# A change to a kernel

A Trainium2 kernel in Tile. Each change is traced through the code before it is run; then its result is given, and at the end why.

## The inputs

From the reference program:

~~~python
D_MODEL = 1024
BATCH = 1
SEQ = 1024
DEPTH = 1
DEC_BATCH = 1
DEC_SEQ = 32
PAST_LEN = 512
CHUNK = 64
RET_HEADS = 4
RET_DK = 128
RET_DV = 128
SB_HEADS = 8
SB_DH = 64
SB_BLOCK = 128
MIX_WIDTH = RET_HEADS * RET_DV + SB_HEADS * SB_DH
N_MEM = 256
MEM_HEADS = 4
MEM_DH = D_MODEL // MEM_HEADS
D_FF = 2816
CONV_W = 3
ROPE_BASE = 10000.0
LN_EPS = 1e-5
RMS_EPS = 1e-6
DN_ALPHA = (2.0 * DEPTH) ** 0.25
DN_BETA = (8.0 * DEPTH) ** -0.25
IN_SIZES = (RET_HEADS * RET_DK, RET_HEADS * RET_DK, RET_HEADS * RET_DV, RET_HEADS * RET_DV,
            SB_HEADS * SB_DH, SB_HEADS * SB_DH, SB_HEADS * SB_DH)
IN_WIDTH = sum(IN_SIZES)
IN_SPLITS = tuple(int(s) for s in np.cumsum(IN_SIZES)[:-1])
kernel_name = "retention_stickbreaking_hybrid_stream_step"
_first_inputs = setup_inputs
_narrow_inputs = setup_inputs
~~~

## The kernel

This version passes the check below. Parts that the changes do not touch are left out, as marked.

~~~python
import math
from contextlib import ExitStack
import numpy as np
import concourse.bass as bass
import concourse.tile as tile
from concourse import mybir
from concourse._compat import with_exitstack
F32 = mybir.dt.float32
F32R = mybir.dt.float32r
AF = mybir.ActivationFunctionType
ALU = mybir.AluOpType
PSUM = bass.MemoryType.PSUM
D = 1024
KT = 8
NP = 1024
NS = 32
NT = NP + NS
NCH = 3
CWS = (384, 384, 288)
CO = (0, 384, 768)
RH = 4
SBH = 8
SDH = 64
PAST = 512
NMEM = 256
MH = 4
MDH = 256
DFF = 2816
NF = DFF // 128
LN_EPS = 1e-5
RMS_EPS = 1e-6
ALPHA = 2.0 ** 0.25
C_COS, C_SIN, C_QD, C_KD, C_MASK, C_INV, C_VAL, C_ID = 0, 576, 1152, 1156, 1160, 1288, 1320, 1352
C_W = 1480
GAMMA = [1.0 - 2.0 ** (-5.0 - h) for h in range(RH)]
# ... lines 36 to 58 left out
def trunk(ctx: ExitStack, tc: tile.TileContext, I, O):
    nc = tc.nc
    ET = ctx.enter_context
    dma = nc.sync.dma_start
    dma_out = nc.sync.dma_start
    def pool(name, space=None, side=None):
        kw = {"space": space} if space is not None else {}
        if side:
            kw["side"] = side
        return tc.tile_pool(name=name, bufs=1, reuse_waits="tile", **kw)
    dr = ET(tc.tile_pool(name="dr", bufs=1, space=bass.MemoryType.DRAM))
    qT_s = dr.tile([512, NT], F32, name="qT_s")
    mix_s = dr.tile([8, 128, KT, 128], F32, name="mix_s")
    mixs_s = dr.tile([128, KT, NS], F32, name="mixs_s")
    o_s = dr.tile([8, 128, KT, 128], F32, name="o_s")
    os_s = dr.tile([128, KT, NS], F32, name="os_s")
    x1_s = dr.tile([NT, D], F32, name="x1_s")
    x2_s = dr.tile([NT, D], F32, name="x2_s")
    cpool = ET(tc.tile_pool(name="cpool", bufs=1))
    wp = ET(tc.tile_pool(name="wp", bufs=9))
    rawp = ET(tc.tile_pool(name="rawp", bufs=4))
    xa = ET(tc.tile_pool(name="xa", bufs=1))
    ident = cpool.tile([128, 128], F32, name="ident")
    mhalf = cpool.tile([128, 1], F32, name="mhalf")
    nc.gpsimd.memset(mhalf, -0.5)
    def raw_tile(shape, name):
        return rawp.tile(shape, F32, name=name, tag="raw")
    def split(raw, hi, lo):
        nc.scalar.copy(hi, raw)
        nc.vector.tensor_tensor(out=lo, in0=raw, in1=hi.bitcast(F32), op=ALU.subtract)
    def load_w(src, shape, name):
        raw = raw_tile(shape, "r" + name)
        dma(out=raw, in_=src)
        hi = wp.tile(shape, F32R, name=name + "h", tag="w")
        lo = wp.tile(shape, F32R, name=name + "l", tag="w")
        split(raw, hi, lo)
        return hi, lo
    def rsqrt(out, var, eps):
        nc.gpsimd.tensor_scalar(out=out, in0=var, scalar1=eps, scalar2=None, op0=ALU.add)
        nc.gpsimd.tensor_tensor(out=out, in0=out, in1=mhalf[:out.shape[0]], op=ALU.pow)
    def mm(out, lhsT, rhs, start, stop):
        nc.tensor.matmul(out, lhsT, rhs, start=start, stop=stop)
    def activations(name):
        return [xa.tile([128, KT, 2, w], F32R, name=f"{name}{c}", tag=f"xc{c}") for c, w in enumerate(CWS)]
    def weave(main, side):
        tm, ts = sum(c for c, _ in main), sum(c for c, _ in side)
        side, dm, ds = list(side), 0.0, 0.0
        for c, f in main:
            f()
            dm += c
            while side and ds + 0.5 * side[0][0] <= dm / tm * ts:
                ds += side[0][0]
                side.pop(0)[1]()
        for _, f in side:
            f()
    PARTS = ((0, 3), (3, 6), (6, 8))
    def feat_chunk(acc, wh, wl, X, ks=(0, KT)):
        for k in range(*ks):
            xh, xl = X(k)
            mm(acc, wh[:, k], xh, k == 0, False)
            mm(acc, wh[:, k], xl, False, False)
            mm(acc, wl[:, k], xh, False, k == KT - 1)
    def chunk_of(XC, c):
        return lambda k: (XC[c][:, k, 0], XC[c][:, k, 1])
    def fold_sample(out, acc):
        nc.scalar.copy(out, acc[32:64, :out.shape[1]])
        nc.vector.tensor_tensor(out=out, in0=acc[0:32, :out.shape[1]], in1=out, op=ALU.add)
    PSM = ExitStack()
    ps = PSM.enter_context(pool("ps", PSUM))
    RP = ExitStack()
    rp_ = RP.enter_context(pool("rp", side="right"))
    SBP = ExitStack()
    sb = SBP.enter_context(pool("sb"))
    def acc_tile():
        return ps.tile([128, 512], F32, name="acc", tag="acc", bufs=2)
    def tr_tile():
        return ps.tile([128, 512], F32, name="tr", tag="tr", bufs=2)
    XC = activations("x")
    def load_x(c):
        for j in range(4):
            raw = raw_tile([128, 2, CWS[c]], f"rx{c}_{j}")
            dma(out=raw, in_=I[f"xT{c}"][:, 2 * j:2 * j + 2])
            split(raw, XC[c][:, 2 * j:2 * j + 2, 0], XC[c][:, 2 * j:2 * j + 2, 1])
    def qk_chunk(m, w, c):
        st = {}
        def part(p):
            if p == 0:
                st["acc"] = acc_tile()
            acc = st["acc"]
            feat_chunk(acc[:, :CWS[c]], w[m][0], w[m][1], chunk_of(XC, c), PARTS[p])
            if p == 2:
                ev = rp_.tile([128, 512], F32, name="ev", tag="ev", bufs=2)
                nc.scalar.copy(ev[:, :CWS[c]], acc[:, :CWS[c]])
                dst = qT_s if m < 4 else O["kT"]
                dma_out(out=dst[128 * (m % 4):128 * (m % 4) + 128, CO[c]:CO[c] + CWS[c]], in_=ev[:, :CWS[c]])
        return [(len(range(*PARTS[p])) * 3 * CWS[c] * 0.00042, lambda p=p: part(p)) for p in range(3)]
    first = {}
    first[0] = load_w(I["wqk"][0], [128, KT, 128], "wqk0")
    load_x(0)
    first[4] = load_w(I["wqk"][4], [128, KT, 128], "wqk4")
    first[1] = load_w(I["wqk"][1], [128, KT, 128], "wqk1")
    load_x(1)
    first[5] = load_w(I["wqk"][5], [128, KT, 128], "wqk5")
# ... lines 162 to 166 left out
    cst = rp_.tile([128, C_ID], F32, name="cst")
    dma(out=cst, in_=I["consts"][:, 0:C_ID])
    dma(out=ident, in_=I["consts"][:, C_ID:C_ID + 128])
    xs = rp_.tile([128, KT, 64], F32R, name="xs")
    nc.gpsimd.tensor_copy(out=xs.rearrange("p k (a b) -> p k a b", a=2), in_=XC[2][:, :, :, 256:288].bitcast(F32))
    def token_tile(acc, W, t, ks=(0, KT)):
        for k in range(*ks):
            wh, wl = (x[:, k % 2] for x in W[k // 2])
            if t < 8:
                xc, sl = XC[t // 3], slice(128 * (t % 3), 128 * (t % 3) + 128)
                mm(acc, xc[:, k, 0, sl], wh, k == 0, False)
                mm(acc, xc[:, k, 0, sl], wl, False, False)
                mm(acc, xc[:, k, 1, sl], wh, False, k == KT - 1)
            else:
                mm(acc[:64], xs[:, k], wh, k == 0, False)
                mm(acc[:64], xs[:, k], wl, False, k == KT - 1)
    Wv = [load_w(I["wv"][u], [128, 2, 512], f"wv{u}") for u in range(4)]
    for t in range(9):
        acc = acc_tile()
        token_tile(acc, Wv, t)
        n = 128 if t < 8 else NS
        ev = rp_.tile([128, 512], F32, name="ev", tag="ev", bufs=2)
# ... lines 189 to 193 left out
    def retention_weights(h):
        return [load_w(I["wret"][h, u], [128, 2, 512], f"wr{h}_{u}") for u in range(4)]
    RW, RS = {}, {}
    def retention_tile(h, t):
        n = 128 if t < 8 else NS
        st = {}
        def load():
            if t == 0:
                RW[h] = retention_weights(h)
        def part(p):
            if p == 0:
                st["acc"] = acc_tile()
            token_tile(st["acc"], RW[h], t, PARTS[p])
        def post():
            if t < 8:
                src = st["acc"]
            else:
                src = rp_.tile([128, 512], F32, name="ev", tag="ev", bufs=2)
# ... lines 212 to 214 left out
            ra = rp_.tile([128, 2, 2, 64], F32, name="ra", tag="ra", bufs=2)
            rb = rp_.tile([128, 2, 2, 64], F32, name="rb", tag="rb", bufs=1)
# ... lines 217 to 223 left out
            sg = rp_.tile([128, 128], F32, name="sg", tag="sg", bufs=2)
            nc.scalar.activation(sg[:n], src[:n, 384:512], AF.Sigmoid)
            vr = rp_.tile([128, 128], F32, name="vr", tag="vr", bufs=2)
# ... lines 227 to 232 left out
        def turn():
            tr = tr_tile()
            nc.tensor.transpose(tr[:, 0:n], st["q"], ident[:n, :n])
            nc.tensor.transpose(tr[:, 128:128 + n], st["k"], ident[:n, :n])
            qk = rp_.tile([128, 2, 128], F32, name="qk", tag="qk", bufs=2)
            nc.scalar.copy(qk[:, :, :n], tr[:, 0:256].rearrange("p (a b) -> p a b", a=2)[:, :, :n])
            st.update(qT=qk[:, 0, :n], kT=qk[:, 1, :n])
        def scores():
            rp = ps.tile([128, 512], F32, name="rps", tag="rps", bufs=1)
            mm(rp[:n, 0:n], st["kT"], st["qT"], True, True)
            sm = rp_.tile([128, 128], F32, name="sm", tag="sm", bufs=1)
            nc.vector.tensor_tensor(out=sm[:n, :n], in0=rp[:n, 0:n], in1=cst[:n, C_MASK:C_MASK + n], op=ALU.mult)
            st.update(rp=rp, sm=sm)
        def mix():
            if t == 0:
                S = None
            elif t < 8:
                S = RS[h]
            else:
                S = rp_.tile([128, 128], F32, name="S", tag="S", bufs=3)
# ... lines 253 to 258 left out
            sq = rp_.tile([128, 128], F32, name="sq", tag="sq", bufs=1)
            ss = rp_.tile([128, 1], F32, name="ss", tag="ss", bufs=2)
# ... lines 261 to 263 left out
            S_new = rp_.tile([128, 128], F32, name="S", tag="S", bufs=3)
# ... lines 265 to 275 left out
        def store():
            tr2 = tr_tile()
            nc.tensor.transpose(tr2[:, 0:n], st["sg"][:n], ident[:n, :n])
            ro = rp_.tile([128, 128], F32, name="ro", tag="ro", bufs=2)
            nc.scalar.copy(ro[:, :n], tr2[:, 0:n])
            dma_out(out=mix_s[t, :, h] if t < 8 else mixs_s[:, h], in_=ro[:, :n])
        return dict(load=load, part=part, post=post, turn=turn, scores=scores, mix=mix, store=store, n=n)
    def retention_steps(tiles):
        T = [retention_tile(h, t) for h, t in tiles]
        N = len(T)
# ... lines 286 to 312 left out
    def z_tile():
        return ps.tile([128, 512], F32, name="z", tag="z", bufs=2)
    def pv_tile():
        return ps.tile([128, 512], F32, name="pv", tag="pv", bufs=1)
    def fold_o(pv, e, w):
        ot = sb.tile([128, 256], F32, name="ot", tag="ot", bufs=2)
        sl = slice(64 * e, 64 * e + 64)
        nc.scalar.copy(ot[sl, :w], pv[64:128, :w])
        nc.vector.tensor_tensor(out=ot[sl, :w], in0=pv[0:64, :w], in1=ot[sl, :w], op=ALU.add)
        return ot[sl, :w]
    def dup_load(raw, src):
        dma(out=raw[0:64], in_=src)
        dma(out=raw[64:128], in_=src)
    def stick_head(hd):
        m, e = hd // 2, hd % 2
        rows = slice(64 * hd, 64 * hd + 64)
        H, F, AT = {}, {}, {}
        def prepare():
# ... lines 331 to 336 left out
            q = sb.tile([128, NP], F32R, name="sq_", tag="sbq", bufs=2)
            nc.scalar.copy(q, qr)
            nc.vector.tensor_tensor(out=q[64:128], in0=qr[64:128], in1=q[64:128].bitcast(F32), op=ALU.subtract)
            kh = sb.tile([128, 1088], F32R, name="kh", tag="kst", bufs=3)
            kl = sb.tile([128, 1088], F32R, name="kl", tag="kst", bufs=3)
            split(kr, kh[:, :NP], kl[:, :NP])
            v = sb.tile([128, 10, 128], F32R, name="v", tag="sbv", bufs=2)
            split(vr, v[:, 0:8, 0:64], v[:, 0:8, 64:128])
            H.update(q=q, kh=kh, kl=kl, v=v)
        def score(i):
# ... lines 347 to 350 left out
            f = sb.tile([128, NP], F32, name="f", tag="f", bufs=2)
            b = sb.tile([128, NP], F32, name="b", tag="b", bufs=2)
# ... lines 353 to 369 left out
        def turn(i, g):
            half = i % 2
            if half == 0 and g == 0:
                for gg in range((i + 5) // 4):
                    AT[gg] = tuple(sb.tile([128, 4, 256], F32R, name=x, tag="at", bufs=4) for x in ("ath", "atl"))
                jz = i + 1
                for x in AT[jz // 4]:
                    nc.gpsimd.memset(x[:, jz % 4, 0:128].bitcast(F32), 0.0)
            j0, j1 = 4 * g, min(4 * g + 4, i + 1)
            tr = tr_tile()
            for j in range(j0, j1):
                nc.tensor.transpose(tr[:, 128 * (j - j0):128 * (j - j0) + 128], F[i][:, 128 * j:128 * j + 128], ident)
            src = tr[:, :128 * (j1 - j0)].rearrange("p (a b) -> p a b", b=128)
            ah, al = AT[g]
            dsl = slice(128 * half, 128 * half + 128)
            split(src, ah[:, 0:j1 - j0, dsl], al[:, 0:j1 - j0, dsl])
        def value(i):
            pv = pv_tile()
            for j in range(i + 1):
                ah, al = AT[j // 4]
                mm(pv[:, :256], H["v"][:, j], ah[:, j % 4], j == 0, False)
                mm(pv[:, :256], H["v"][:, j], al[:, j % 4], False, j == i)
            o = fold_o(pv, e, 256)
            dma_out(out=mix_s[i - 1:i + 1, 64 * e:64 * e + 64, 4 + m].rearrange("t p c -> p t c"),
                    in_=o.rearrange("p (t c) -> p t c", t=2))
# ... lines 395 to 401 left out
    NK = PAST + NS
    def stick_sample(m):
        H = {}
        def prepare():
# ... lines 406 to 410 left out
            qr = sb.tile([128, 2, NS], F32, name="qrs", tag="qrs", bufs=1)
# ... lines 412 to 416 left out
            kh = sb.tile([128, 2, NK], F32R, name="kh", tag="kst", bufs=3)
            kl = sb.tile([128, 2, NK], F32R, name="kl", tag="kst", bufs=3)
            split(kr, kh, kl)
            v = sb.tile([128, 5, 2, 128], F32R, name="v", tag="sbv", bufs=2)
            split(vr[:, 0:4], v[:, 0:4, :, 0:64], v[:, 0:4, :, 64:128])
            split(vr[:NS, 4], v[:NS, 4, :, 0:64], v[:NS, 4, :, 64:128])
            q = sb.tile([128, 2, 64], F32R, name="qs", tag="qs", bufs=1)
# ... lines 424 to 429 left out
        def score():
            q, kh, kl = H["q"], H["kh"], H["kl"]
            f = sb.tile([128, NP], F32, name="f", tag="f", bufs=2)
            b = sb.tile([128, NP], F32, name="b", tag="b", bufs=2)
# ... lines 434 to 446 left out
        def turn():
            b = H["b"]
            tr = tr_tile()
            ah = sb.tile([128, 5, 64], F32R, name="ath", tag="at", bufs=4)
            al = sb.tile([128, 5, 64], F32R, name="atl", tag="at", bufs=4)
            for j in range(5):
                cw = 128 if j < 4 else NS
                nc.tensor.transpose(tr[:cw, 64 * j:64 * j + 64], b[:64, 128 * j:128 * j + cw], ident[:64, :64])
            split(tr[:, 0:256].rearrange("p (a b) -> p a b", b=64), ah[:, 0:4], al[:, 0:4])
            split(tr[:NS, 256:320], ah[:NS, 4], al[:NS, 4])
            H.update(ah=ah, al=al)
        def value():
            v, ah, al = H["v"], H["ah"], H["al"]
            for e in range(2):
                pv = pv_tile()
                for j in range(5):
                    n = 128 if j < 4 else NS
                    mm(pv[:, :NS], v[:n, j, e], ah[:n, j, 32 * e:32 * e + 32], j == 0, False)
                    mm(pv[:, :NS], v[:n, j, e], al[:n, j, 32 * e:32 * e + 32], False, j == 4)
                o = fold_o(pv, e, NS)
                dma_out(out=mixs_s[64 * e:64 * e + 64, 4 + m], in_=o)
        return (2.0, prepare), [((2.5, score), [(2.0, turn), (2.0, value)])]
    def stick_steps():
# ... lines 470 to 473 left out
        pending = []
        for n, (_, blocks) in enumerate(jobs):
            for i, (score, rest) in enumerate(blocks):
                out.append(score)
                out += pending
                pending = rest
                if i == max(0, len(blocks) - 4) and n + 1 < len(jobs):
                    out.append(jobs[n + 1][0])
        return out + pending
    QW = {}
    def load_qk(m):
        QW[m] = load_w(I["wqk"][m], [128, KT, 128], f"wqk{m}")
    main = []
    for m in (2, 6, 3, 7):
        main.append((0.01, lambda m=m: load_qk(m)))
        for c in range(NCH):
            main += qk_chunk(m, QW, c)
    ret = retention_steps([(h, t) for h in range(RH) for t in range(9)])
    NEND = 3 * 31
    weave(main + ret[:NEND], stick_steps())
    SBP.close()
    a8 = ET(tc.tile_pool(name="a8", bufs=8, reuse_waits="tile"))
    def load_wo(src, name, n_w=0):
        W = []
        for k in range(KT):
            if k >= KT - n_w:
                W.append(load_w(src[128 * k:128 * k + 128], [128, D], f"{name}{k}"))
                continue
            raw = raw_tile([128, D], f"r{name}{k}")
            dma(out=raw, in_=src[128 * k:128 * k + 128])
            w = a8.tile([128, 2, D], F32R, name=f"{name}{k}", tag="a8")
            split(raw, w[:, 0], w[:, 1])
            W.append((w[:, 0], w[:, 1]))
        return W
    WO = load_wo(I["wo"], "wo")
    for _, f in ret[NEND:]:
# ... lines 510 to 512 left out
    def layer_norm(p, r, n, g, b, out, g_eng=None, b_eng=None):
        st = p.tile([128, 2, 6], F32, name="st", tag="st", bufs=3)
        for s in range(2):
            nc.vector.bn_stats(out=st[:n, s], in_=r[:n, 512 * s:512 * s + 512])
        mv = p.tile([128, 2], F32, name="mv", tag="mv", bufs=3)
        nc.vector.bn_aggr(out=mv[:n], in_=st[:n])
        rs = p.tile([128, 2], F32, name="rs", tag="rs", bufs=3)
        rsqrt(rs[:n, 0:1], mv[:n, 1:2], LN_EPS)
        nc.vector.scalar_tensor_tensor(out=rs[:n, 1:2], in0=mv[:n, 0:1], scalar=-1.0, in1=rs[:n, 0:1],
                                       op0=ALU.mult, op1=ALU.mult)
        nc.scalar.activation(r[:n], r[:n], AF.Identity, scale=rs[:n, 0:1], bias=rs[:n, 1:2])
        (g_eng or nc.vector).tensor_tensor(out=r[:n], in0=r[:n], in1=g[:n], op=ALU.mult)
        (b_eng or nc.vector).tensor_tensor(out=out[:n], in0=r[:n], in1=b[:n], op=ALU.add)
    def load_gb(t, i):
        for j, nm in enumerate(("g", "b")):
            dma(out=t[:, j], in_=I[f"ln{i}_{nm}"].partition_broadcast(128))
        return t[:, 0], t[:, 1]
    def out_proj(p, psp, W, src, src_s, resid, lni, XT, x_out, m_slot):
        g, b = load_gb(p.tile([128, 2, D], F32, name="gb"), lni)
        for t in range(9):
            n = 128 if t < 8 else NS
            rows = slice(128 * t, 128 * t + n)
            mr = raw_tile([128, KT, n], f"mr{lni}_{t}")
            dma(out=mr, in_=src[t] if t < 8 else src_s)
            xr = raw_tile([128, D], f"xr{lni}_{t}")
            dma(out=xr[:n], in_=resid[rows])
            mh, ml, both = m_slot(n)
            split(mr, mh, ml)
            r = p.tile([128, D], F32, name="r", tag="r", bufs=3)
            for s in range(2):
                cs = slice(512 * s, 512 * s + 512)
                acc = psp.tile([128, 512], F32, name="acc", tag="acc2", bufs=4)
                for k in range(KT):
                    wh, wl = W[k]
                    if t < 8:
                        mm(acc, mh[:, k], wh[:, cs], k == 0, False)
                        mm(acc, mh[:, k], wl[:, cs], False, False)
                        mm(acc, ml[:, k], wh[:, cs], False, k == KT - 1)
                    else:
                        mm(acc[:64], both[:, k], wh[:, cs], k == 0, False)
                        mm(acc[:64], both[:, k], wl[:, cs], False, k == KT - 1)
                if t < 8:
                    nc.vector.scalar_tensor_tensor(out=r[:, cs], in0=xr[:, cs], scalar=ALPHA, in1=acc,
                                                   op0=ALU.mult, op1=ALU.add)
                else:
                    fold_sample(r[:NS, cs], acc)
                    nc.vector.scalar_tensor_tensor(out=r[:NS, cs], in0=xr[:NS, cs], scalar=ALPHA, in1=r[:NS, cs],
                                                   op0=ALU.mult, op1=ALU.add)
            layer_norm(p, r, n, g, b, r)
            dma_out(out=x_out[rows], in_=r[:n])
            off = 128 * (t % 3) if t < 8 else 256
            dst = XT[min(t // 3, 2)]
            for gq in range(2):
                tr = psp.tile([128, 4, 128], F32, name="trx", tag="trx", bufs=2)
                for j in range(4):
                    k = 4 * gq + j
                    nc.tensor.transpose(tr[:, j, :n], r[:n, 128 * k:128 * k + 128], ident[:n, :n])
                ks = slice(4 * gq, 4 * gq + 4)
                split(tr[:, :, :n], dst[:, ks, 0, off:off + n], dst[:, ks, 1, off:off + n])
    def w_slots(n):
        if n == 128:
            return tuple(wp.tile([128, KT, 128], F32R, name=x, tag="w") for x in ("mh", "ml")) + (None,)
        both = wp.tile([128, KT, 64], F32R, name="ms", tag="w")
        return both[:, :, 0:32], both[:, :, 32:64], both
    def a8_slots(n):
        if n == 128:
            x = a8.tile([128, 2, KT, 128], F32R, name="mhl", tag="a8")
            return x[:, 0], x[:, 1], None
        both = a8.tile([128, KT, 64], F32R, name="ms", tag="a8")
        return both[:, :, 0:32], both[:, :, 32:64], both
    X1 = activations("x1")
    with pool("p2", side="right") as p2, pool("ps2", PSUM) as ps2:
        out_proj(p2, ps2, WO, mix_s, mixs_s, I["x"], 1, X1, x1_s, w_slots)
    MT = [load_w(I["memT"][g], [128, 4, NMEM], f"mt{g}") for g in range(2)]
    def mem_t(k):
        return MT[k // 4][0][:, k % 4], MT[k // 4][1][:, k % 4]
    P3 = ExitStack()
    p3 = P3.enter_context(pool("p3", side="right"))
    ps3 = P3.enter_context(pool("ps3", PSUM))
    def kv_store(acc, dst_h, dst_l, out):
        ev = p3.tile([128, 256], F32, name="ev3", tag="ev3", bufs=2)
        nc.scalar.copy(ev, acc)
        nc.vector.tensor_copy(out=dst_h, in_=ev)
        nc.vector.tensor_tensor(out=dst_l, in0=ev, in1=dst_h.bitcast(F32), op=ALU.subtract)
        dma_out(out=out, in_=ev)
    def acc3():
        return ps3.tile([128, 512], F32, name="acc3", tag="acc3", bufs=3)
    def memory_kv(h):
        kv = a8.tile([128, 2, 4, 256], F32R, name="kv", tag="a8")
        for d in range(2):
            m = 2 * h + d
            wh, wl = load_w(I["wkm"][m], [128, KT, 128], f"wkm{m}")
            acc = acc3()
            feat_chunk(acc[:, :NMEM], wh, wl, mem_t)
            kv_store(acc[:, :NMEM], kv[:, 0, d], kv[:, 1, d], O["mkT"][128 * m:128 * m + 128])
        accs = [acc3(), acc3()]
        for u in range(2):
            wh, wl = load_w(I["wvm"][h, u], [128, 4, 256], f"wvm{h}_{u}")
            for t in range(2):
                for j in range(4):
                    k = 4 * u + j
                    mh, ml = (x[:, 128 * t:128 * t + 128] for x in mem_t(k))
                    mm(accs[t][:, :256], mh, wh[:, j], k == 0, False)
                    mm(accs[t][:, :256], mh, wl[:, j], False, False)
                    mm(accs[t][:, :256], ml, wh[:, j], False, k == KT - 1)
        for t in range(2):
            kv_store(accs[t][:, :256], kv[:, 0, 2 + t], kv[:, 1, 2 + t],
                     O["mv"][128 * t:128 * t + 128, MDH * h:MDH * h + MDH])
        return kv
    def cached_kv(h):
        raw = raw_tile([128, 4, 256], f"ckv{h}")
        dma(out=raw[:, 0:2], in_=I["cmk"][h])
        dma(out=raw[:, 2:4], in_=I["cmv"][h].rearrange("(t p) d -> p t d", p=128))
        kv = a8.tile([128, 2, 4, 256], F32R, name="kvs", tag="a8")
        split(raw, kv[:, 0], kv[:, 1])
        return kv
    def memory_head(h, Q, kv, blk):
        tiles = (2 * blk, 2 * blk + 1) if blk < 4 else (8,)
        w = 256 if blk < 4 else NS
        pT = p3.tile([128, 2, 2, 256], F32R, name="pT", tag="pT", bufs=2)
        for ti, t in enumerate(tiles):
            n = 128 if t < 8 else NS
            cs = slice(128 * t, 128 * t + n)
            sc = ps3.tile([128, 256], F32, name="sc", tag="sc", bufs=2)
            for d in range(2):
                mm(sc[:n], Q[d][:, 0, cs], kv[:, 0, d], d == 0, False)
                mm(sc[:n], Q[d][:, 0, cs], kv[:, 1, d], False, False)
                mm(sc[:n], Q[d][:, 1, cs], kv[:, 0, d], False, d == 1)
            mx = p3.tile([128, 1], F32, name="mx", tag="mx", bufs=3)
            nc.vector.reduce_max(out=mx[:n], in_=sc[:n], axis=mybir.AxisListType.X)
            nc.vector.tensor_scalar(out=mx[:n], in0=mx[:n], scalar1=-0.0625, scalar2=None, op0=ALU.mult)
            ex = p3.tile([128, 256], F32, name="ex", tag="ex", bufs=3)
            sm = p3.tile([128, 1], F32, name="sm3", tag="sm3", bufs=3)
            nc.scalar.activation(ex[:n], sc[:n], AF.Exp, scale=0.0625, bias=mx[:n], accum_out=sm[:n])
            nc.vector.reciprocal(out=sm[:n], in_=sm[:n])
            nc.vector.tensor_scalar(out=ex[:n], in0=ex[:n], scalar1=sm[:n], scalar2=None, op0=ALU.mult)
            tr = ps3.tile([128, 2, 128], F32, name="tr3", tag="tr3", bufs=2)
            for j in range(2):
                nc.tensor.transpose(tr[:, j, :n], ex[:n, 128 * j:128 * j + 128], ident[:n, :n])
            split(tr[:, :, :n], pT[:, 0, :, 128 * ti:128 * ti + n], pT[:, 1, :, 128 * ti:128 * ti + n])
        ot = p3.tile([128, 2, 256], F32, name="ot3", tag="ot3", bufs=2)
        ov = ps3.tile([128, 2, 256], F32, name="ov", tag="ov", bufs=1)
        for m in range(2):
            ms = slice(128 * m, 128 * m + 128)
            for j in range(2):
                mm(ov[:, m, :w], kv[:, 0, 2 + j, ms], pT[:, 0, j, :w], j == 0, False)
                mm(ov[:, m, :w], kv[:, 0, 2 + j, ms], pT[:, 1, j, :w], False, False)
                mm(ov[:, m, :w], kv[:, 1, 2 + j, ms], pT[:, 0, j, :w], False, j == 1)
        nc.scalar.copy(ot[:, :, :w], ov[:, :, :w])
        for m in range(2):
            if blk < 4:
                dma_out(out=o_s[2 * blk:2 * blk + 2, :, 2 * h + m].rearrange("t p c -> p t c"),
                        in_=ot[:, m].rearrange("p (t c) -> p t c", t=2))
            else:
                dma_out(out=os_s[:, 2 * h + m], in_=ot[:, m, :w])
    for h in range(MH):
        kv = memory_kv(h)
        Q = []
        for m in (2 * h, 2 * h + 1):
            wh, wl = load_w(I["wqm"][m], [128, KT, 128], f"wqm{m}")
            q = a8.tile([128, 2, NT], F32R, name="qm", tag="a8")
            for c in range(NCH):
                sl = slice(CO[c], CO[c] + CWS[c])
                acc = acc3()
                feat_chunk(acc[:, :CWS[c]], wh, wl, chunk_of(X1, c))
                split(acc[:, :CWS[c]], q[:, 0, sl], q[:, 1, sl])
            Q.append(q)
        memory_head(h, Q, cached_kv(h), 4)
        for blk in range(4):
            memory_head(h, Q, kv, blk)
    P3.close()
    WM = load_wo(I["wom"], "wom", n_w=3)
    X2 = activations("x2")
    with pool("p3b", side="right") as p3b, pool("ps3b", PSUM) as ps3b:
        out_proj(p3b, ps3b, WM, o_s, os_s, x1_s, 2, X2, x2_s, a8_slots)
    p4 = ET(pool("p4", side="right"))
    ps4 = ET(pool("ps4", PSUM))
    UW = NT + 4
    HW = NT + 2
    cw = p4.tile([128, 2 * NF, 4], F32, name="cw")
    dma(out=cw, in_=I["conv"])
    cstate = p4.tile([128, 2 * NF, 2], F32, name="cstate")
    dma(out=cstate, in_=I["cstate"])
    cout = p4.tile([128, 2 * NF, 4], F32, name="cout")
    ACC = [a8.tile([128, 2, D], F32, name=f"accd{i}", tag="a8") for i in range(5)]
    def conv_half(m):
        wh, wl = load_w(I["wup"][m], [128, KT, 128], f"wup{m}")
        u = p4.tile([128, UW], F32, name="u", tag="u", bufs=2)
        nc.gpsimd.memset(u[:, 0:2], 0.0)
        nc.gpsimd.tensor_copy(out=u[:, NP + 2:NP + 4], in_=cstate[:, m])
        for c in range(NCH):
            acc = ps4.tile([128, 512], F32, name="acc4", tag="acc4", bufs=4)
            feat_chunk(acc[:, :CWS[c]], wh, wl, chunk_of(X2, c))
            np_ = min(CWS[c], NP - CO[c])
            nc.scalar.copy(u[:, 2 + CO[c]:2 + CO[c] + np_], acc[:, :np_])
            if c == 2:
                nc.scalar.copy(u[:, NP + 4:UW], acc[:, np_:CWS[c]])
        nc.gpsimd.tensor_copy(out=cout[:, m, 0:2], in_=u[:, NP:NP + 2])
        nc.gpsimd.tensor_copy(out=cout[:, m, 2:4], in_=u[:, UW - 2:UW])
        cv = p4.tile([128, HW], F32, name="cv", tag="cv", bufs=2)
        nc.vector.tensor_scalar(out=cv, in0=u[:, 2:UW], scalar1=cw[:, m, 2:3], scalar2=cw[:, m, 3:4],
                                op0=ALU.mult, op1=ALU.add)
        nc.vector.scalar_tensor_tensor(out=cv, in0=u[:, 1:UW - 1], scalar=cw[:, m, 1:2], in1=cv,
                                       op0=ALU.mult, op1=ALU.add)
        nc.vector.scalar_tensor_tensor(out=cv, in0=u[:, 0:UW - 2], scalar=cw[:, m, 0:1], in1=cv,
                                       op0=ALU.mult, op1=ALU.add)
        return cv
    for grp in range(NF // 2):
        H, HS, WD = [], [], []
        for i in (2 * grp, 2 * grp + 1):
            ca = conv_half(i)
            nc.scalar.activation(ca, ca, AF.Silu)
            cg = conv_half(NF + i)
            nc.vector.tensor_tensor(out=ca, in0=ca, in1=cg, op=ALU.mult)
            hid = a8.tile([128, 2, NP], F32R, name="hid", tag="a8")
            hs = p4.tile([128, 64], F32R, name="hs", tag="hs", bufs=2)
            split(ca[:, :NP], hid[:, 0], hid[:, 1])
            split(ca[:, NP + 2:HW], hs[:, 0:32], hs[:, 32:64])
            H.append(hid)
            HS.append(hs)
            WD.append(load_w(I["wdown"][128 * i:128 * i + 128], [128, D], f"wd{i}"))
        for t in range(9):
            n = 128 if t < 8 else NS
            dn = ps4.tile([128, 2, 512], F32, name="dn", tag="dn", bufs=2)
            for s in range(2):
                cs = slice(512 * s, 512 * s + 512)
                for i in range(2):
                    wh, wl = WD[i]
                    if t < 8:
                        ts_ = slice(128 * t, 128 * t + 128)
                        mm(dn[:, s], H[i][:, 0, ts_], wh[:, cs], i == 0, False)
                        mm(dn[:, s], H[i][:, 0, ts_], wl[:, cs], False, False)
                        mm(dn[:, s], H[i][:, 1, ts_], wh[:, cs], False, i == 1)
                    else:
                        mm(dn[:64, s], HS[i], wh[:, cs], i == 0, False)
                        mm(dn[:64, s], HS[i], wl[:, cs], False, i == 1)
            a = ACC[t // 2][:n, t % 2]
            dnf = dn.rearrange("p a b -> p (a b)")
            if grp == 0:
                xr = raw_tile([128, D], f"x2r{t}")
                dma(out=xr[:n], in_=x2_s[128 * t:128 * t + n])
                nc.vector.scalar_tensor_tensor(out=a, in0=xr[:n], scalar=ALPHA, in1=dnf[:n], op0=ALU.mult, op1=ALU.add)
            else:
                nc.vector.tensor_tensor(out=a, in0=dnf[:n], in1=a, op=ALU.add)
            if t == 8:
                fs = p4.tile([128, D], F32, name="fs", tag="cv", bufs=2)
                nc.scalar.copy(fs[:NS], dnf[32:64])
                nc.vector.tensor_tensor(out=a, in0=a, in1=fs[:NS], op=ALU.add)
    dma_out(out=O["cout"], in_=cout)
    g3, b3 = load_gb(a8.tile([128, 2, D], F32, name="gb3", tag="a8"), 3)
    for t in range(9):
        n = 128 if t < 8 else NS
        a = ACC[t // 2][:, t % 2]
        layer_norm(p4, a, n, g3, b3, a, g_eng=nc.gpsimd if t % 2 else nc.vector,
                   b_eng=nc.vector if t % 2 else nc.gpsimd)
        dma_out(out=O["y"][128 * t:128 * t + n], in_=a[:n])
OUTS = {"y": (NT, D), "kT": (512, NT), "v": (NT, 512), "st_p": (RH, 128, 128), "st_s": (RH, 128, 128),
        "cout": (128, 2 * NF, 4), "mkT": (D, NMEM), "mv": (NMEM, D)}
def lay_out(i):
    a = {k: np.asarray(v) for k, v in i.items()}
# ... lines 773 to 775 left out
    def kblocks(w, kk, nb):
        K, N = w.shape
        return c(w.reshape(K // (128 * kk), kk, 128, N // nb, nb).transpose(3, 0, 2, 1, 4))
    def mtiles(w):
        return kblocks(w, 8, 128)[:, 0]
    r = w_in[:, :2048].reshape(D, 4, RH, 128).transpose(0, 2, 1, 3).reshape(D, 2048)
    ck = a["cache_sb_k"][0, 0].reshape(4, 2, PAST, SDH)
    cv = a["cache_sb_v"][0, 0].reshape(4, 2, 4, 128, SDH)
    cmk = a["cache_mem_k"][0, 0]
    conv = np.concatenate([a["conv_w"][0], a["conv_b"]], 0)
    return {
        "consts": constants(),
        "x": x,
        **{f"xT{j}": c(x.T[:, CO[j]:CO[j] + CWS[j]].reshape(KT, 128, CWS[j]).transpose(1, 0, 2)) for j in range(NCH)},
        "wv": kblocks(w_in[:, 3072:], 2, 512)[0],
        "wqk": mtiles(w_in[:, 2048:3072]),
        "wret": kblocks(r, 2, 512),
        "ck": c(ck.transpose(0, 3, 1, 2)),
        "cv": c(cv.transpose(0, 3, 2, 1, 4).reshape(4, 128, 4, 128)),
        "state_ret": c(a["state_ret"][0, 0]),
        "memT": c(a["mem_prompt"][0].T.reshape(2, 4, 128, NMEM).transpose(0, 2, 1, 3)),
        "wkm": mtiles(a["w_k_mem"][0]),
        "wvm": kblocks(a["w_v_mem"][0], 4, 256),
        "wo": c(a["w_o"][0]),
        "wqm": mtiles(a["w_q_mem"][0]),
        "cmk": c(cmk.transpose(0, 2, 1).reshape(MH, 2, 128, NMEM).transpose(0, 2, 1, 3)),
        "cmv": c(a["cache_mem_v"][0, 0]),
        "wom": c(a["w_o_mem"][0]),
        "wup": mtiles(a["w_up"][0]),
        "wdown": c(a["w_down"][0]),
        "conv": c(conv.reshape(4, 2 * NF, 128).transpose(2, 1, 0)),
        "cstate": c(a["state_ffn_conv"][0, 0].reshape(2, 2 * NF, 128).transpose(2, 1, 0)),
        **{f"ln{j}_{s}": c(a[f"ln{j}_{s}"][0]) for j in (1, 2, 3) for s in "gb"},
    }
def gather(r):
    c = np.ascontiguousarray
    kT = r["kT"].reshape(SBH, SDH, NT).transpose(0, 2, 1)
    v = r["v"].reshape(NT, SBH, SDH).transpose(1, 0, 2)
    co = r["cout"].transpose(2, 1, 0).reshape(4, 2 * DFF)
    mk = r["mkT"].reshape(MH, MDH, NMEM).transpose(0, 2, 1)
    mv = r["mv"].reshape(NMEM, MH, MDH).transpose(1, 0, 2)
    out = (r["y"][None, :NP], r["y"][None, NP:], kT[None, None, :, :NP], v[None, None, :, :NP],
           r["st_p"][None, None], co[None, None, :2], mk[None, None], mv[None, None],
           kT[None, None, :, NP:], v[None, None, :, NP:], r["st_s"][None, None], co[None, None, 2:])
    return tuple(c(o) for o in out)
def build(nc, arrays):
    I = {k: nc.dram_tensor("in_" + k, v.shape, F32, kind="ExternalInput").ap() for k, v in arrays.items()}
    O = {k: nc.dram_tensor("out_" + k, s, F32, kind="ExternalOutput").ap() for k, s in OUTS.items()}
    with tile.TileContext(nc) as tc:
        trunk(tc, I, O)
def kernel(**inputs):
    import concourse.bacc as bacc
    from concourse.bass_utils import run_bass_kernel_spmd
    nc = bacc.Bacc("TRN2", target_bir_lowering=False, num_devices=1)
    arrays = lay_out(inputs)
    build(nc, arrays)
    r = run_bass_kernel_spmd(nc, [{"in_" + k: v for k, v in arrays.items()}], core_ids=[0])
    return gather({k: r.results[0]["out_" + k] for k in OUTS})
~~~

## The check

Each version is built for the chip and then run in the instruction-level simulator with its race detector on. The run must end, and the outputs must be finite and agree with the reference within bounds. A version can fail by a data race, a semaphore race, a deadlock, NaN or inf, wrong values, a read of memory that it has not written, or a refusal by the build. The simulator fills memory that was never written with NaN and refuses most reads of bytes that still belong to an earlier tile. Tile gives a tile its slot at its first write; tiles of one tag take their slots in the order in which the code first writes them, while other ready work may be reordered; a deadlock over slots is found when the kernel is built.

## Change 1, to the kernel above

~~~diff
--- before.py
+++ after.py
@@ -529,7 +529,18 @@
         return t[:, 0], t[:, 1]
     def out_proj(p, psp, W, src, src_s, resid, lni, XT, x_out, m_slot):
         g, b = load_gb(p.tile([128, 2, D], F32, name="gb"), lni)
-        for t in range(9):
+        def transposes(t, n, r):
+            off = 128 * (t % 3) if t < 8 else 256
+            dst = XT[min(t // 3, 2)]
+            for gq in range(2):
+                tr = psp.tile([128, 4, 128], F32, name="trx", tag="trx", bufs=2)
+                for j in range(4):
+                    k = 4 * gq + j
+                    nc.tensor.transpose(tr[:, j, :n], r[:n, 128 * k:128 * k + 128], ident[:n, :n])
+                ks = slice(4 * gq, 4 * gq + 4)
+                split(tr[:, :, :n], dst[:, ks, 0, off:off + n], dst[:, ks, 1, off:off + n])
+        pending = None
+        for t in (0, 1, 2, 3, 4, 5, 8, 6, 7):
             n = 128 if t < 8 else NS
             rows = slice(128 * t, 128 * t + n)
             mr = raw_tile([128, KT, n], f"mr{lni}_{t}")
@@ -558,17 +569,12 @@
                     fold_sample(r[:NS, cs], acc)
                     nc.vector.scalar_tensor_tensor(out=r[:NS, cs], in0=xr[:NS, cs], scalar=ALPHA, in1=r[:NS, cs],
                                                    op0=ALU.mult, op1=ALU.add)
+            if pending:
+                transposes(*pending)
             layer_norm(p, r, n, g, b, r)
             dma_out(out=x_out[rows], in_=r[:n])
-            off = 128 * (t % 3) if t < 8 else 256
-            dst = XT[min(t // 3, 2)]
-            for gq in range(2):
-                tr = psp.tile([128, 4, 128], F32, name="trx", tag="trx", bufs=2)
-                for j in range(4):
-                    k = 4 * gq + j
-                    nc.tensor.transpose(tr[:, j, :n], r[:n, 128 * k:128 * k + 128], ident[:n, :n])
-                ks = slice(4 * gq, 4 * gq + 4)
-                split(tr[:, :, :n], dst[:, ks, 0, off:off + n], dst[:, ks, 1, off:off + n])
+            pending = (t, n, r)
+        transposes(*pending)
     def w_slots(n):
         if n == 128:
             return tuple(wp.tile([128, KT, 128], F32R, name=x, tag="w") for x in ("mh", "ml")) + (None,)
@@ -586,6 +592,12 @@
     MT = [load_w(I["memT"][g], [128, 4, NMEM], f"mt{g}") for g in range(2)]
     def mem_t(k):
         return MT[k // 4][0][:, k % 4], MT[k // 4][1][:, k % 4]
+    def load_mem_t(g):
+        raw = raw_tile([128, 4, NMEM], f"rmt{g}")
+        dma(out=raw, in_=I["memT"][g])
+        x = a8.tile([128, 2, 4, NMEM], F32R, name=f"mta{g}", tag="a8")
+        split(raw, x[:, 0], x[:, 1])
+        return x[:, 0], x[:, 1]
     P3 = ExitStack()
     p3 = P3.enter_context(pool("p3", side="right"))
     ps3 = P3.enter_context(pool("ps3", PSUM))
@@ -596,17 +608,22 @@
         nc.vector.tensor_tensor(out=dst_l, in0=ev, in1=dst_h.bitcast(F32), op=ALU.subtract)
         dma_out(out=out, in_=ev)
     def acc3():
-        return ps3.tile([128, 512], F32, name="acc3", tag="acc3", bufs=3)
+        return ps3.tile([128, 512], F32, name="acc3", tag="acc3", bufs=2)
     def memory_kv(h):
-        kv = a8.tile([128, 2, 4, 256], F32R, name="kv", tag="a8")
-        for d in range(2):
+        st = {}
+        def keys(d):
+            if d == 0:
+                st["kv"] = KV[h] = a8.tile([128, 2, 4, 256], F32R, name="kv", tag="a8")
+            kv = st["kv"]
             m = 2 * h + d
             wh, wl = load_w(I["wkm"][m], [128, KT, 128], f"wkm{m}")
             acc = acc3()
             feat_chunk(acc[:, :NMEM], wh, wl, mem_t)
             kv_store(acc[:, :NMEM], kv[:, 0, d], kv[:, 1, d], O["mkT"][128 * m:128 * m + 128])
-        accs = [acc3(), acc3()]
-        for u in range(2):
+        def values(u):
+            if u == 0:
+                st["accs"] = [acc3(), acc3()]
+            accs, kv = st["accs"], st["kv"]
             wh, wl = load_w(I["wvm"][h, u], [128, 4, 256], f"wvm{h}_{u}")
             for t in range(2):
                 for j in range(4):
@@ -615,10 +632,10 @@
                     mm(accs[t][:, :256], mh, wh[:, j], k == 0, False)
                     mm(accs[t][:, :256], mh, wl[:, j], False, False)
                     mm(accs[t][:, :256], ml, wh[:, j], False, k == KT - 1)
-        for t in range(2):
-            kv_store(accs[t][:, :256], kv[:, 0, 2 + t], kv[:, 1, 2 + t],
-                     O["mv"][128 * t:128 * t + 128, MDH * h:MDH * h + MDH])
-        return kv
+                if u == 1:
+                    kv_store(accs[t][:, :256], kv[:, 0, 2 + t], kv[:, 1, 2 + t],
+                             O["mv"][128 * t:128 * t + 128, MDH * h:MDH * h + MDH])
+        return [(2.6, lambda: keys(0)), (2.6, lambda: keys(1)), (2.6, lambda: values(0)), (2.6, lambda: values(1))]
     def cached_kv(h):
         raw = raw_tile([128, 4, 256], f"ckv{h}")
         dma(out=raw[:, 0:2], in_=I["cmk"][h])
@@ -626,18 +643,38 @@
         kv = a8.tile([128, 2, 4, 256], F32R, name="kvs", tag="a8")
         split(raw, kv[:, 0], kv[:, 1])
         return kv
-    def memory_head(h, Q, kv, blk):
-        tiles = (2 * blk, 2 * blk + 1) if blk < 4 else (8,)
-        w = 256 if blk < 4 else NS
-        pT = p3.tile([128, 2, 2, 256], F32R, name="pT", tag="pT", bufs=2)
-        for ti, t in enumerate(tiles):
+    KV, KVS, QM, WQ = {}, {}, {}, {}
+    def q_chunk(h, c):
+        def half(d):
+            if c == 0:
+                WQ[h, d] = load_w(I["wqm"][2 * h + d], [128, KT, 128], f"wqm{h}_{d}")
+            if d == 0:
+                QM[h, c] = a8.tile([128, 2, 2, CWS[c]], F32R, name="qm", tag="a8")
+            q = QM[h, c]
+            acc = acc3()
+            feat_chunk(acc[:, :CWS[c]], *WQ[h, d], chunk_of(X1, c))
+            split(acc[:, :CWS[c]], q[:, d, 0], q[:, d, 1])
+        return [(3.9, lambda: half(0)), (3.9, lambda: half(1))]
+    def memory_steps(h, tiles):
+        sample = tiles[0] == 8
+        w = NS if sample else 128 * len(tiles)
+        T, st = {}, {}
+        def scores(ti):
+            t = tiles[ti]
             n = 128 if t < 8 else NS
-            cs = slice(128 * t, 128 * t + n)
+            if ti == 0:
+                st["kv"] = KVS[h] if sample else KV[h]
+                st["pT"] = p3.tile([128, 2, 2, 384], F32R, name="pT", tag="pT", bufs=2)
+            kv = st["kv"]
+            c = min(t // 3, 2)
+            off = 128 * t - CO[c]
+            cs = slice(off, off + n)
+            q = QM[h, c]
             sc = ps3.tile([128, 256], F32, name="sc", tag="sc", bufs=2)
             for d in range(2):
-                mm(sc[:n], Q[d][:, 0, cs], kv[:, 0, d], d == 0, False)
-                mm(sc[:n], Q[d][:, 0, cs], kv[:, 1, d], False, False)
-                mm(sc[:n], Q[d][:, 1, cs], kv[:, 0, d], False, d == 1)
+                mm(sc[:n], q[:, d, 0, cs], kv[:, 0, d], d == 0, False)
+                mm(sc[:n], q[:, d, 0, cs], kv[:, 1, d], False, False)
+                mm(sc[:n], q[:, d, 1, cs], kv[:, 0, d], False, d == 1)
             mx = p3.tile([128, 1], F32, name="mx", tag="mx", bufs=3)
             nc.vector.reduce_max(out=mx[:n], in_=sc[:n], axis=mybir.AxisListType.X)
             nc.vector.tensor_scalar(out=mx[:n], in0=mx[:n], scalar1=-0.0625, scalar2=None, op0=ALU.mult)
@@ -646,40 +683,57 @@
             nc.scalar.activation(ex[:n], sc[:n], AF.Exp, scale=0.0625, bias=mx[:n], accum_out=sm[:n])
             nc.vector.reciprocal(out=sm[:n], in_=sm[:n])
             nc.vector.tensor_scalar(out=ex[:n], in0=ex[:n], scalar1=sm[:n], scalar2=None, op0=ALU.mult)
+            T[ti] = ex
+        def turn(ti):
+            n = 128 if tiles[ti] < 8 else NS
+            pT = st["pT"]
             tr = ps3.tile([128, 2, 128], F32, name="tr3", tag="tr3", bufs=2)
             for j in range(2):
-                nc.tensor.transpose(tr[:, j, :n], ex[:n, 128 * j:128 * j + 128], ident[:n, :n])
+                nc.tensor.transpose(tr[:, j, :n], T[ti][:n, 128 * j:128 * j + 128], ident[:n, :n])
             split(tr[:, :, :n], pT[:, 0, :, 128 * ti:128 * ti + n], pT[:, 1, :, 128 * ti:128 * ti + n])
-        ot = p3.tile([128, 2, 256], F32, name="ot3", tag="ot3", bufs=2)
-        ov = ps3.tile([128, 2, 256], F32, name="ov", tag="ov", bufs=1)
-        for m in range(2):
+        def values(m):
+            kv, pT = st["kv"], st["pT"]
+            if m == 0:
+                st["ot"] = p3.tile([128, 2, 384], F32, name="ot3", tag="ot3", bufs=1)
+            ot = st["ot"]
+            ov = ps3.tile([128, 384], F32, name="ov", tag="ov", bufs=2)
             ms = slice(128 * m, 128 * m + 128)
             for j in range(2):
-                mm(ov[:, m, :w], kv[:, 0, 2 + j, ms], pT[:, 0, j, :w], j == 0, False)
-                mm(ov[:, m, :w], kv[:, 0, 2 + j, ms], pT[:, 1, j, :w], False, False)
-                mm(ov[:, m, :w], kv[:, 1, 2 + j, ms], pT[:, 0, j, :w], False, j == 1)
-        nc.scalar.copy(ot[:, :, :w], ov[:, :, :w])
-        for m in range(2):
-            if blk < 4:
-                dma_out(out=o_s[2 * blk:2 * blk + 2, :, 2 * h + m].rearrange("t p c -> p t c"),
-                        in_=ot[:, m].rearrange("p (t c) -> p t c", t=2))
+                mm(ov[:, :w], kv[:, 0, 2 + j, ms], pT[:, 0, j, :w], j == 0, False)
+                mm(ov[:, :w], kv[:, 0, 2 + j, ms], pT[:, 1, j, :w], False, False)
+                mm(ov[:, :w], kv[:, 1, 2 + j, ms], pT[:, 0, j, :w], False, j == 1)
+            nc.scalar.copy(ot[:, m, :w], ov[:, :w])
+            if sample:
+                dma_out(out=os_s[:, 2 * h + m], in_=ot[:, m, :w])
             else:
-                dma_out(out=os_s[:, 2 * h + m], in_=ot[:, m, :w])
+                dma_out(out=o_s[tiles[0]:tiles[-1] + 1, :, 2 * h + m].rearrange("t p c -> p t c"),
+                        in_=ot[:, m, :w].rearrange("p (t c) -> p t c", c=128))
+        return ([(0.65, lambda i=i: scores(i)) for i in range(len(tiles))],
+                [(0.25, lambda i=i: turn(i)) for i in range(len(tiles))],
+                [(0.003 * w, lambda m=m: values(m)) for m in range(2)])
+    def cache_step(h):
+        KVS[h] = cached_kv(h)
+    def attention_of(h, c):
+        if c < 2:
+            sc, tu, va = memory_steps(h, (3 * c, 3 * c + 1, 3 * c + 2))
+            return [sc[0], sc[1], tu[0], sc[2], tu[1], tu[2]] + va
+        s0, t0, v0 = memory_steps(h, (8,))
+        sc, tu, va = memory_steps(h, (6, 7))
+        return [(0.1, lambda: cache_step(h)), sc[0], s0[0], tu[0], sc[1], t0[0], tu[1]] + v0 + va
+    MKV = [memory_kv(h) for h in range(MH)]
+    for _, f in MKV[0]:
+        f()
+    MT = [load_mem_t(g) for g in range(2)]
+    side = []
     for h in range(MH):
-        kv = memory_kv(h)
-        Q = []
-        for m in (2 * h, 2 * h + 1):
-            wh, wl = load_w(I["wqm"][m], [128, KT, 128], f"wqm{m}")
-            q = a8.tile([128, 2, NT], F32R, name="qm", tag="a8")
-            for c in range(NCH):
-                sl = slice(CO[c], CO[c] + CWS[c])
-                acc = acc3()
-                feat_chunk(acc[:, :CWS[c]], wh, wl, chunk_of(X1, c))
-                split(acc[:, :CWS[c]], q[:, 0, sl], q[:, 1, sl])
-            Q.append(q)
-        memory_head(h, Q, cached_kv(h), 4)
-        for blk in range(4):
-            memory_head(h, Q, kv, blk)
+        for c in range(NCH):
+            main = q_chunk(h, c)
+            if c < 2 and h + 1 < MH:
+                main += MKV[h + 1][2 * c:2 * c + 2]
+            weave(main, side)
+            side = attention_of(h, c)
+    for _, f in side:
+        f()
     P3.close()
     WM = load_wo(I["wom"], "wom", n_w=3)
     X2 = activations("x2")
@@ -717,54 +771,69 @@
         nc.vector.scalar_tensor_tensor(out=cv, in0=u[:, 0:UW - 2], scalar=cw[:, m, 0:1], in1=cv,
                                        op0=ALU.mult, op1=ALU.add)
         return cv
-    for grp in range(NF // 2):
-        H, HS, WD = [], [], []
-        for i in (2 * grp, 2 * grp + 1):
-            ca = conv_half(i)
-            nc.scalar.activation(ca, ca, AF.Silu)
-            cg = conv_half(NF + i)
-            nc.vector.tensor_tensor(out=ca, in0=ca, in1=cg, op=ALU.mult)
+    HID, WD = {}, {}
+    def gate(i, ca):
+        nc.scalar.activation(ca, ca, AF.Silu)
+    def hidden(i, ca, cg):
+        nc.vector.tensor_tensor(out=ca, in0=ca, in1=cg, op=ALU.mult)
+        if i < NF - 1:
             hid = a8.tile([128, 2, NP], F32R, name="hid", tag="a8")
-            hs = p4.tile([128, 64], F32R, name="hs", tag="hs", bufs=2)
-            split(ca[:, :NP], hid[:, 0], hid[:, 1])
-            split(ca[:, NP + 2:HW], hs[:, 0:32], hs[:, 32:64])
-            H.append(hid)
-            HS.append(hs)
-            WD.append(load_w(I["wdown"][128 * i:128 * i + 128], [128, D], f"wd{i}"))
-        for t in range(9):
-            n = 128 if t < 8 else NS
-            dn = ps4.tile([128, 2, 512], F32, name="dn", tag="dn", bufs=2)
-            for s in range(2):
-                cs = slice(512 * s, 512 * s + 512)
-                for i in range(2):
-                    wh, wl = WD[i]
-                    if t < 8:
-                        ts_ = slice(128 * t, 128 * t + 128)
-                        mm(dn[:, s], H[i][:, 0, ts_], wh[:, cs], i == 0, False)
-                        mm(dn[:, s], H[i][:, 0, ts_], wl[:, cs], False, False)
-                        mm(dn[:, s], H[i][:, 1, ts_], wh[:, cs], False, i == 1)
-                    else:
-                        mm(dn[:64, s], HS[i], wh[:, cs], i == 0, False)
-                        mm(dn[:64, s], HS[i], wl[:, cs], False, i == 1)
-            a = ACC[t // 2][:n, t % 2]
-            dnf = dn.rearrange("p a b -> p (a b)")
-            if grp == 0:
-                xr = raw_tile([128, D], f"x2r{t}")
-                dma(out=xr[:n], in_=x2_s[128 * t:128 * t + n])
-                nc.vector.scalar_tensor_tensor(out=a, in0=xr[:n], scalar=ALPHA, in1=dnf[:n], op0=ALU.mult, op1=ALU.add)
-            else:
-                nc.vector.tensor_tensor(out=a, in0=dnf[:n], in1=a, op=ALU.add)
-            if t == 8:
-                fs = p4.tile([128, D], F32, name="fs", tag="cv", bufs=2)
-                nc.scalar.copy(fs[:NS], dnf[32:64])
-                nc.vector.tensor_tensor(out=a, in0=a, in1=fs[:NS], op=ALU.add)
+        else:
+            hid = xa.tile([128, 2, NP], F32R, name="hid", tag="xc0")
+        hs = p4.tile([128, 64], F32R, name="hs", tag="hs", bufs=4)
+        split(ca[:, :NP], hid[:, 0], hid[:, 1])
+        split(ca[:, NP + 2:HW], hs[:, 0:32], hs[:, 32:64])
+        HID[i] = (hid, hs)
+    def down(tiles, t, first):
+        n = 128 if t < 8 else NS
+        dn = ps4.tile([128, 2, 512], F32, name="dn", tag="dn", bufs=2)
+        for s in range(2):
+            cs = slice(512 * s, 512 * s + 512)
+            for i in tiles:
+                wh, wl = WD[i]
+                hid, hs = HID[i]
+                if t < 8:
+                    ts_ = slice(128 * t, 128 * t + 128)
+                    mm(dn[:, s], hid[:, 0, ts_], wh[:, cs], i == tiles[0], False)
+                    mm(dn[:, s], hid[:, 0, ts_], wl[:, cs], False, False)
+                    mm(dn[:, s], hid[:, 1, ts_], wh[:, cs], False, i == tiles[-1])
+                else:
+                    mm(dn[:64, s], hs, wh[:, cs], i == tiles[0], False)
+                    mm(dn[:64, s], hs, wl[:, cs], False, i == tiles[-1])
+        a = ACC[t // 2][:n, t % 2]
+        dnf = dn.rearrange("p a b -> p (a b)")
+        if first:
+            xr = raw_tile([128, D], f"x2r{t}")
+            dma(out=xr[:n], in_=x2_s[128 * t:128 * t + n])
+            nc.vector.scalar_tensor_tensor(out=a, in0=xr[:n], scalar=ALPHA, in1=dnf[:n], op0=ALU.mult, op1=ALU.add)
+        else:
+            nc.vector.tensor_tensor(out=a, in0=dnf[:n], in1=a, op=ALU.add)
+        if t == 8:
+            fs = p4.tile([128, D], F32, name="fs", tag="cv", bufs=2)
+            nc.scalar.copy(fs[:NS], dnf[32:64])
+            nc.vector.tensor_tensor(out=a, in0=a, in1=fs[:NS], op=ALU.add)
+    def load_wd(i):
+        WD[i] = load_w(I["wdown"][128 * i:128 * i + 128], [128, D], f"wd{i}")
+    pending = None
+    for i in range(NF):
+        ca = conv_half(i)
+        gate(i, ca)
+        if pending:
+            for t in range(9):
+                down(pending, t, pending[0] == 0)
+            pending = None
+        cg = conv_half(NF + i)
+        hidden(i, ca, cg)
+        load_wd(i)
+        if i % 2 and i < NF - 3:
+            pending = (i - 1, i)
     dma_out(out=O["cout"], in_=cout)
-    g3, b3 = load_gb(a8.tile([128, 2, D], F32, name="gb3", tag="a8"), 3)
-    for t in range(9):
+    g3, b3 = load_gb(xa.tile([128, 2, D], F32, name="gb3", tag="xc1"), 3)
+    for t in (8, 0, 1, 2, 3, 4, 5, 6, 7):
         n = 128 if t < 8 else NS
+        down(tuple(range(NF - 4, NF)), t, False)
         a = ACC[t // 2][:, t % 2]
-        layer_norm(p4, a, n, g3, b3, a, g_eng=nc.gpsimd if t % 2 else nc.vector,
-                   b_eng=nc.vector if t % 2 else nc.gpsimd)
+        layer_norm(p4, a, n, g3, b3, a)
         dma_out(out=O["y"][128 * t:128 * t + n], in_=a[:n])
 OUTS = {"y": (NT, D), "kT": (512, NT), "v": (NT, 512), "st_p": (RH, 128, 128), "st_s": (RH, 128, 128),
         "cout": (128, 2 * NF, 4), "mkT": (D, NMEM), "mv": (NMEM, D)}
~~~

### Trace

1. The hunks in order.
 - `out_proj`: the transposes move into `transposes(t, n, r)` and run one tile late; the tile order becomes 0..5, 8, 6, 7. Tags r, trx, acc2, xc0..2.
 - `load_mem_t`: memory tokens loaded a second time, into a8.
 - `acc3`: bufs 3 to 2.
 - `memory_kv`: becomes four closures.
 - `q_chunk` and `QM[h, c]`: one [128,2,2,CWS[c]] tile per chunk, tag a8.
 - `memory_steps`: pT widens to 384, ot3 widens with bufs=1, ov becomes [128,384] with bufs=2.
 - Driver: `weave(main, side)` over h and c.
 - Feed-forward: `down` runs after the next tile's first half; the last four hidden tiles are projected at the end. hid 21 goes to xc0, gb3 to xc1, hs bufs=4.
 - Final norm: order 8, 0..7, on the Vector engine.

2. `out_proj`, first trips. At t=0 `pending` is None, so r0 is normalized in place and stored. At t=1 r1 is written by `scalar_tensor_tensor`, then `transposes(0, 128, r0)` reads the normalized r0, then r1 is normalized. Does r overflow its 3 slots? Only r(t) and r(t-1) are live, so two. After the loop `transposes(*pending)` handles t=7, still inside `with pool("p2"...)`.

3. Columns of XT. t=5 gives chunk 1, offset 256. t=8 gives `min(8 // 3, 2)` = 2, offset 256, width 32. t=6 and t=7 give chunk 2, offsets 0 and 128. Together 256+32 = 288 = CWS[2], so all nine tiles cover every column later read. The m_slot branch for n=32 does not depend on position. trx (2) and acc2 (4) take 6 banks.

4. Which MT does `mem_t` read? It is a closure over the trunk variable MT. `MKV[0]` runs before `MT = [load_mem_t(g) ...]` and sees the wp copies; heads 1 to 3 run later and see the a8 copies. `x[:, 0]` is [128,4,256], so `MT[k // 4][0][:, k % 4]` has the same form. Both halves are written by `split` before any read.

5. wp, 9 slots. During MKV[0]: MT holds 4 and one weight pair 2, so 6. During head h: `WQ[h, 0]` and `WQ[h, 1]` hold 4 through c=2, plus one wkm or wvm pair, so 6. WQ[h] is last read in c=2, before WQ[h+1] is loaded.

6. a8, 8 slots: is there a point with nine live tiles? The busiest is (h+1, c=0), where the side is `attention_of(h, 2)`. Live: MT 2, KV[h], KV[h+1], QM[h,2], the new QM[h+1,0], KVS[h] from `cache_step`, and KV[h+2] from `keys(0)`. That is exactly 8. QM[h,1] had its last read in the previous weave, which drains its side with `for _, f in side: f()`. KV[h-1] was finished during (h, 0). At c=1 the count is MT 2, KV[h+1], KV[h+2], QM[.,0], QM[.,1], so 6. Since each tag is first written in code order and every tile needed to free a slot has its last read earlier in the code, no cycle forms.

7. acc3 with 2 slots. `values(0)` takes both accumulators and holds them until `values(1)`. Does another acc3 tile come between? In c=1 main is half(0), half(1), values(0), values(1); the side between uses only sc, tr3 and ov. At c=0 only keys are added. None comes between. Banks: acc3 2 + sc 2 + tr3 2 + ov 2 = 8; ov is 1536 bytes, one bank. Start falls at k == 0 in u=0, stop at k == 7 in u=1, and no other group opens in those banks.

8. `memory_steps` for tiles (3,4,5): chunk 1, offsets 0, 128, 256 in QM[h,1], width 384. For (6,7) and (8,): offsets 0, 128, 256 in QM[h,2], width 288. Is `QM[h, c]` complete? Both halves ran in the previous weave's main. KV[h] for h≥1 is completed by `MKV[h][2:4]` during (h-1, 1). `KVS[h]` is set by the first side step, ahead of `s0[0]`, which looks it up at run time.

9. Order inside a side: sc0, sc1, tu0, sc2, tu1, tu2, so at most two ex tiles are live of 3. In c=2 two pT tiles are live, of 2; the third belongs to the next weave, after both are read. ot3 has one slot: v0's two values and their DMAs precede `va`, whose first write waits for their release. pT columns 0..w-1 are all written by the turns before `pT[:, 0, j, :w]` is read, and `o_s[tiles[0]:tiles[-1] + 1]` matches w/128 tiles.

10. First weave: side is empty, ts = 0, the `while side` test is false, and tm is positive. No division by zero. The last side (head 3, c=2) is run by the loop after, before `P3.close()`.

11. SBUF. p3 now: pT 12288, ex 3072, ev3 2048, ot3 3072, sum 20480, plus six [128,1] tiles. p2, which fits in the passing code beside the same pools: gb 8192, r 12288, sum 20480, plus nine small tiles. p3 is no larger. The a8 slot shrinks from 8448 bytes (the old qm) to 8192. p4 holds 704+352+704+8480+8464+1024 = 19728 plus nine small tiles, below p2.

12. Feed-forward pending. NF=22, so `i % 2 and i < 19` gives pairs (0,1) ... (16,17); 18 to 21 remain for `range(NF - 4, NF)`. All 22 are covered once. `first` is true only for pending[0] == 0, so ACC is initialized at i=2 before any add.

13. a8 in this phase: ACC 5 plus hids. Pair (0,1) is read at i=2 before hid 2 is written. At the end hids 18, 19, 20 bring 8. hid 21 takes xc0: is X2[0] still being read? Its last read is `conv_half(43)`, called before `hidden(21, ...)`. The tile is 8192 bytes in a 24576 byte slot. gb3 in xc1 is likewise after X2[1]'s last read.

14. wp at the end: WD 18, 19, 20 hold 6; each conv_half(21) and conv_half(43) adds 2, so 8; then WD21 makes 8 of 9. hs has 4 live of 4.

15. cv, 2 slots: at i=2 ca is live when `down` at t=8 allocates fs. Two. fs is read by the add before `cg = conv_half(NF + i)` takes a slot. ca was already passed through Silu by `gate`. Two slots suffice on every trip.

16. `down` flags: start at tiles[0], stop at tiles[-1], with s in its own bank, since 512 fp32 fill one 2 KiB bank as the Trainium skill's PSUM page states. With four tiles at the end the first matmul alone starts. For t=8 rows 0:32 and 32:64 of dn are written and folded as before. dn 4 banks and acc4 4 banks make 8.

17. Final norm: each t runs its `down` first, then normalizes its own ACC half and stores it; gain and bias on the Vector engine use only SBUF operands. Tiles 0 and 1 share ACC[0] in disjoint halves.

18. No fault follows from the steps. The riskiest access is the eighth a8 tile, KV[h+2], written while head h's last attention is pending; it closes because `QM[h, c]` two chunks back was drained by `for _, f in side`. A pass is expected.

Verdict before the run: it passes the check (chance of passing: 88 in 100).

### Result

The version passed the check.

## Why change 1 passed

A near version deadlocked:

~~~text
DeadlockException: Deadlock detected!
Tile wkm2l_7335 (needed by I-7337, InstTensorTensor from kernel.py::88) is waiting for a slot of tag 'w' of pool 'wp' (bufs=9); all of that tag's slots are held by mt0h_7102, mt0l_7103, mt1h_7108, mt1l_7109, wkm2h_7334, wqm0_0h_7265, wqm0_0l_7266, wqm0_1h_7299, wqm0_1l_7300.
Tile rwqm1_0_7744 (needed by I-7745, InstDMACopy from kernel.py::91) is waiting for a slot of tag 'raw' of pool 'rawp' (bufs=4); all of that tag's slots are held by rwkm2_7332, rwkm3_7368, rwvm1_0_7521, rwvm1_1_7561.
If the tiles on a line above must be live at the same time, raise bufs= for their tag or give some of them another tag.
  line 890, in kernel: build(nc, arrays)
[cut]
~~~

From that version to this one:

~~~diff
--- before.py
+++ after.py
@@ -593,4 +593,10 @@
     def mem_t(k):
         return MT[k // 4][0][:, k % 4], MT[k // 4][1][:, k % 4]
+    def load_mem_t(g):
+        raw = raw_tile([128, 4, NMEM], f"rmt{g}")
+        dma(out=raw, in_=I["memT"][g])
+        x = a8.tile([128, 2, 4, NMEM], F32R, name=f"mta{g}", tag="a8")
+        split(raw, x[:, 0], x[:, 1])
+        return x[:, 0], x[:, 1]
     P3 = ExitStack()
     p3 = P3.enter_context(pool("p3", side="right"))
@@ -643,9 +649,10 @@
             if c == 0:
                 WQ[h, d] = load_w(I["wqm"][2 * h + d], [128, KT, 128], f"wqm{h}_{d}")
-                QM[h, d] = a8.tile([128, 2, NT], F32R, name="qm", tag="a8")
-            sl = slice(CO[c], CO[c] + CWS[c])
+            if d == 0:
+                QM[h, c] = a8.tile([128, 2, 2, CWS[c]], F32R, name="qm", tag="a8")
+            q = QM[h, c]
             acc = acc3()
             feat_chunk(acc[:, :CWS[c]], *WQ[h, d], chunk_of(X1, c))
-            split(acc[:, :CWS[c]], QM[h, d][:, 0, sl], QM[h, d][:, 1, sl])
+            split(acc[:, :CWS[c]], q[:, d, 0], q[:, d, 1])
         return [(3.9, lambda: half(0)), (3.9, lambda: half(1))]
     def memory_steps(h, tiles):
@@ -660,11 +667,13 @@
                 st["pT"] = p3.tile([128, 2, 2, 384], F32R, name="pT", tag="pT", bufs=2)
             kv = st["kv"]
-            cs = slice(128 * t, 128 * t + n)
+            c = min(t // 3, 2)
+            off = 128 * t - CO[c]
+            cs = slice(off, off + n)
+            q = QM[h, c]
             sc = ps3.tile([128, 256], F32, name="sc", tag="sc", bufs=2)
             for d in range(2):
-                q = QM[h, d]
-                mm(sc[:n], q[:, 0, cs], kv[:, 0, d], d == 0, False)
-                mm(sc[:n], q[:, 0, cs], kv[:, 1, d], False, False)
-                mm(sc[:n], q[:, 1, cs], kv[:, 0, d], False, d == 1)
+                mm(sc[:n], q[:, d, 0, cs], kv[:, 0, d], d == 0, False)
+                mm(sc[:n], q[:, d, 0, cs], kv[:, 1, d], False, False)
+                mm(sc[:n], q[:, d, 1, cs], kv[:, 0, d], False, d == 1)
             mx = p3.tile([128, 1], F32, name="mx", tag="mx", bufs=3)
             nc.vector.reduce_max(out=mx[:n], in_=sc[:n], axis=mybir.AxisListType.X)
@@ -715,4 +724,5 @@
     for _, f in MKV[0]:
         f()
+    MT = [load_mem_t(g) for g in range(2)]
     side = []
     for h in range(MH):
~~~

The easiest place to break is tag `w` of `wp`, with 9 slots. In the near version the token copies `mt0h`, `mt0l`, `mt1h`, `mt1l` stay there, since every later `keys` and `values` reads them. The new order also holds all four `wqm0` tiles from c=0 to c=2 while the next head's `keys` run. The message lists those 4 + 4 plus `wkm2h`: nine, and `wkm2l` needs a tenth. The `wqm0` tiles are released only after c=2, which comes later in the code; likely the queue stalls there, and `rwqm1_0` waits behind four raws held by `rwkm2`, `rwkm3`, `rwvm1_0`, `rwvm1_1`.

`MT = [load_mem_t(g) for g in range(2)]` after `MKV[0]` puts the tokens for heads 1 to 3 in `a8`, so `wp` peaks at 4 + 2 = 6 in that loop. `a8` has 8 slots, and with `QM[h, c]` per chunk the two extra tiles fit: at (h+1, 0) the count is 2 MT, 3 KV, 1 KVS and 2 QM, 8 in all, of which 7 are live at once, since by the costs `weave` places `sc[1]`, the last read of `QM[h, 2]`, before `keys(0)` writes `KV[h+2]`. With the old `QM[h, d]` the count would be 10, with 9 live at once in code order in `half(1)` (not run).

The rule comes from the message and Tile's slot order: tiles that must be live at the same time must fit their tag's bufs.

On a chip. No chip run of this version is shown, and a pass in the simulator leaves that open.

The trace in hindsight. Steps 4 and 5 decided it: rebinding MT moves later heads to the a8 copies, so `wp` needs 6 of 9. Step 6 closes the price: no point has nine live a8 tiles. Its "exactly 8" is one too many, and so is the "eighth a8 tile" of step 18: `QM[h, 2]` has its last read in `sc[1]`, which `weave` places after `half(1)` and before `keys(0)`, so at most 7 of 8 are live at once. The conclusion stands, and recounted, the other steps hold. Step 18 names the a8 tile as riskiest; the near run shows `wp` was where it had actually broken, which step 5 had already counted. The result settles the slot doubts over a8, wp, acc3 and cv in this build, and the SBUF fit of steps 11 and 13. No step leaned on left-out lines.

To carry over. When work of the next head is interleaved with the current one, count per tag every tile that is live at the busiest point, long-lived operands included; when tiles are moved to another tag to relieve one, count that tag again too.
